# A change to a kernel

A Trainium2 kernel in Tile for eight cores. Each change is traced through the code before it is run; then its result is given, and at the end why.

## The inputs

From the reference program:

~~~python
D_MODEL = 1024
BATCH = 1
SEQ = 1024
DEPTH = 1
HEAD_DIM = 128
HEADS_PER_GROUP = 4
ATTN_PATTERNS = ((128, 1), (512, 4), (2048, 16))
N_ATTN_HEADS = HEADS_PER_GROUP * len(ATTN_PATTERNS)
ATTN_QKV_WIDTH = N_ATTN_HEADS * HEAD_DIM
ATTN_OUT_WIDTH = HEADS_PER_GROUP * HEAD_DIM
FOURIER_GROUPS = 4
FOURIER_GROUP_DIM = 128
FOURIER_WIDTH = FOURIER_GROUPS * FOURIER_GROUP_DIM
N_BRANCHES = 2
IN_WIDTH = 3 * ATTN_QKV_WIDTH + FOURIER_WIDTH + N_BRANCHES * D_MODEL
D_FF = 2752
NUM_BUCKETS = 32
MAX_EXACT = 8
MAX_DISTANCE = 1024
NEG_INF = -1e30
LN_EPS = 1e-5
ALPHA = (2 * DEPTH) ** 0.25
BETA = (8 * DEPTH) ** -0.25
kernel_name = "hybrid_dilated_attn_fnet_macaron_encoder"
_drawn_inputs = setup_float32
def setup_float32(seed: int = 0) -> dict:
    key = jax.random.key(0)
    ks = jax.random.split(key, 20)
    def nrm(k, shape, scale):
        return jax.random.normal(k, shape, jnp.float32) * scale
    D, F = D_MODEL, D_FF
    return {
        "x": nrm(ks[0], (BATCH, SEQ, D), 1.0),
        "ln1_g": 1.0 + nrm(ks[1], (DEPTH, D), 0.02),
        "ln1_b": nrm(ks[2], (DEPTH, D), 0.02),
        "ffn1_w_gate": nrm(ks[3], (DEPTH, D, F), D ** -0.5),
        "ffn1_w_up": nrm(ks[4], (DEPTH, D, F), D ** -0.5),
        "ffn1_w_down": nrm(ks[5], (DEPTH, F, D), F ** -0.5 * BETA),
        "w_in": nrm(ks[6], (DEPTH, D, IN_WIDTH), D ** -0.5),
        "b_in": nrm(ks[7], (DEPTH, IN_WIDTH), 0.02),
        "rel_bias": nrm(ks[8], (NUM_BUCKETS, N_ATTN_HEADS), 0.5),
        "w_proj_attn": nrm(ks[9], (DEPTH, ATTN_OUT_WIDTH, D), ATTN_OUT_WIDTH ** -0.5),
        "w_proj_fourier": nrm(ks[10], (DEPTH, FOURIER_WIDTH, D), FOURIER_WIDTH ** -0.5),
        "w_out": nrm(ks[11], (DEPTH, D, D), D ** -0.5 * BETA),
        "ln2_g": 1.0 + nrm(ks[12], (DEPTH, D), 0.02),
        "ln2_b": nrm(ks[13], (DEPTH, D), 0.02),
        "ffn2_w_gate": nrm(ks[14], (DEPTH, D, F), D ** -0.5),
        "ffn2_w_up": nrm(ks[15], (DEPTH, D, F), D ** -0.5),
        "ffn2_w_down": nrm(ks[16], (DEPTH, F, D), F ** -0.5 * BETA),
        "ln3_g": 1.0 + nrm(ks[17], (DEPTH, D), 0.02),
        "ln3_b": nrm(ks[18], (DEPTH, D), 0.02),
    }
def setup_float32(seed=0):
    import zlib
    import numpy as np
    out = dict(_drawn_inputs(seed))
    spreads = {}
    factors = {'ln1_b': 2.692,
     'b_in': 8.0,
     'rel_bias': 4.519,
     'ln2_g': 2.862,
     'ln2_b': 2.719,
     'ln3_g': 2.875,
     'ln3_b': 2.903}
    for name, (base, spread) in spreads.items():
        noise = np.random.default_rng([zlib.crc32(name.encode()), seed]).standard_normal(out[name].shape)
        drawn = base * np.exp(spread * noise) if base else spread * noise
        out[name] = __import__('jax').numpy.asarray(drawn.astype(out[name].dtype))
    for name, factor in factors.items():
        out[name] = (out[name] * factor).astype(out[name].dtype)
    return out
def setup_inputs():
    return {k: jnp.asarray(v).astype(jnp.bfloat16) for k, v in setup_float32(0).items()}
~~~

## The kernel

This version passes the check below.

~~~python
import math
import numpy as np
import ml_dtypes
import concourse.bass as bass
from concourse import mybir
from concourse.masks import make_identity
BF = mybir.dt.bfloat16
F32 = mybir.dt.float32
AF = mybir.ActivationFunctionType
ALU = mybir.AluOpType
AX = mybir.AxisListType
ALL = ("core_a", "core_b", "hbm")
ALPHA = 2 ** 0.25
EPS = 1e-5
NEG = -1e30
SCALE = 128 ** -0.5
KB = 1024
G8 = [list(range(8))]
def input_shard_spec():
    return {
        "ffn1_w_gate": (None, None, ALL),
        "ffn1_w_up": (None, None, ALL),
        "ffn1_w_down": (None, ALL, None),
    }
def _bucket(rel):
    rel = np.asarray(rel)
    n = np.abs(rel)
    nf = np.maximum(n, 1).astype(np.float32)
    large = 8 + (np.log(nf / np.float32(8)) / np.float32(math.log(128.0)) * np.float32(8)).astype(np.int32)
    large = np.minimum(large, 15)
    return (rel > 0).astype(np.int32) * 16 + np.where(n < 8, n, large)
def _bias_onehot():
    d = np.arange(-256, 256)
    out = np.zeros((2, 33, 10, 512), np.float32)
    for p in range(2):
        for v, u in enumerate((1, 2, 4, 5, 0, 1, 3, 4, 6, 7)):
            if u < 6:
                m = (u % 3) - 1
                off = 4 * d + 2 * m + (0 if u < 3 else 1 - 2 * p)
                ok = np.abs(off) <= 64
                rel = off
            elif u == 6:
                ok = np.abs(d) <= 64
                rel = 4 * d
            else:
                ok = d % 4 == 0
                rel = 16 * (d // 4)
            b = _bucket(rel)
            for i in range(512):
                out[p, b[i] if ok[i] else 32, v, i] = 1.0
    return out.reshape(2, 33, 10 * 512).astype(ml_dtypes.bfloat16)
def _dft_seq():
    out = np.zeros((2, 128, 4, 2, 512), np.float64)
    row = np.arange(128)
    S, h, a, s = np.meshgrid(np.arange(8), np.arange(2), np.arange(16), np.arange(2), indexing="ij")
    base = (512 * h + 64 * S + 4 * a + 2 * s).reshape(-1)
    for p in range(2):
        f = base + p
        for c in range(4):
            n = 4 * row + 2 * (c % 2) + (p if c < 2 else 1 - p)
            ang = 2 * np.pi * ((n[:, None] * f[None, :]) % 1024) / 1024
            out[p, :, c, 0] = np.cos(ang) / 32
            out[p, :, c, 1] = -np.sin(ang) / 32
    return out.reshape(2, 128, 4096).astype(np.float32).astype(ml_dtypes.bfloat16)
def _dft_dim():
    i = np.arange(128)
    ang = 2 * np.pi * ((i[:, None] * i[None, :]) % 128) / 128
    m = np.concatenate([np.cos(ang), np.sin(ang)], 1) / math.sqrt(128)
    return m.astype(np.float32).astype(ml_dtypes.bfloat16)
def kernel(tc, ins, outs):
    nc = tc.nc
    t_oneh = nc.inline_tensor(_bias_onehot(), name="t_oneh")
    t_seq = nc.inline_tensor(_dft_seq(), name="t_seq")
    t_dim = nc.inline_tensor(_dft_dim(), name="t_dim")
    t_flip = nc.inline_tensor(np.eye(128, dtype=np.float32)[::-1].astype(ml_dtypes.bfloat16), name="t_flip")
    t_sgn = nc.inline_tensor(np.repeat(np.array([[1.0], [-1.0]], np.float32), 128, 1).reshape(2, 128, 1), name="t_sgn")
    with (
        tc.sbuf_pool(name="pers", bufs=1) as pers,
        tc.sbuf_pool(name="main", bufs=1) as main,
        tc.psum_pool(name="ps", bufs=8) as pp,
        tc.tile_pool(name="dr", bufs=1, space=bass.MemoryType.DRAM) as dp,
        tc.manual_schedule(),
    ):
        _body(tc, nc, ins, outs, pers, main, pp, dp, t_oneh, t_seq, t_dim, t_flip, t_sgn)
def _body(tc, nc, ins, outs, pers, main, pp, dp, t_oneh, t_seq, t_dim, t_flip, t_sgn):
    x = ins["x"][0]
    w_in = ins["w_in"][0]
    b_in = ins["b_in"][0]
    out = outs[0][0]
    pid = nc.sync.partition_id()
    slot = pid // 2
    par = pid % 2
    vpar = nc.vector.partition_id() % 2
    def M(name, shape, dt, off):
        return main.tile(shape, dt, name=name, offset=int(off * KB))
    def PS(dt=F32, cols=512):
        return pp.tile([128, cols], dt, name="mm", tag="mm")
    recent = []
    def load(out_ap, in_ap, depth=3):
        d = nc.sync.dma_start(out=out_ap, in_=in_ap)
        if len(recent) >= depth:
            tc.add_manual_dep(d.ins, recent[-depth].ins.name,
                              mybir.DependencyInfo(mybir.DependencyClass.Sync, mybir.DependencyReason.DATA),
                              reason="bounded queue")
        recent.append(d)
    xT = M("xT", [128, 8, 1024], BF, 0)
    w1g = M("w1g", [128, 8, 344], BF, 16)
    w1u = M("w1u", [128, 8, 344], BF, 22)
    w1d = M("w1d", [128, 3, 1024], BF, 28)
    aT = M("aT", [128, 3, 2, 4, 128], BF, 34)
    g1v = ins["ffn1_w_gate"][0].rearrange("(k p) f -> p k f", p=128)
    u1v = ins["ffn1_w_up"][0].rearrange("(k p) f -> p k f", p=128)
    for k in range(8):
        nc.sync.dma_start_transpose(out=xT[:, k, 0:512], in_=x[0:512, k * 128:(k + 1) * 128])
        if k < 2:
            nc.scalar.dma_start(out=w1g[:, k, :], in_=g1v[:, k, :])
            nc.scalar.dma_start(out=w1u[:, k, :], in_=u1v[:, k, :])
        elif k % 2 == 0:
            nc.scalar.dma_start(out=w1g[:, k:k + 2, :], in_=g1v[:, k:k + 2, :])
            nc.scalar.dma_start(out=w1u[:, k:k + 2, :], in_=u1v[:, k:k + 2, :])
    for k in range(8):
        nc.sync.dma_start_transpose(out=xT[:, k, 512:1024], in_=x[512:1024, k * 128:(k + 1) * 128])
    d1 = ins["ffn1_w_down"][0]
    load(w1d[:, 0:2, :], d1[0:256].rearrange("(k p) d -> p k d", p=128))
    load(w1d[0:88, 2, :], d1[256:344])
    ident = pers.tile([128, 128], BF, name="ident")
    make_identity(nc, ident[:])
    mhalf = pers.tile([128, 1], F32, name="mhalf")
    nc.gpsimd.memset(mhalf[:], -0.5)
    relb = pers.tile([33, 3], BF, name="relb")
    nc.gpsimd.memset(relb[32:33, :], NEG)
    rows = pers.tile([44, 128], BF, name="rows")
    b_dyn = b_in[0:5120].rearrange("(m s c) -> s m c", s=4, c=128)
    nc.sync.dma_start(out=rows[0:10, :], in_=b_dyn[bass.ds(slot, 1)].rearrange("s m c -> (s m) c"))
    nc.sync.dma_start(out=rows[10:12, :], in_=b_in[5120:7168].rearrange("(r m c) -> r m c", r=8, c=128)[bass.ds(pid, 1)].rearrange("r m c -> (r m) c"))
    for i, nm in enumerate(["ln1_g", "ln1_b", "ln2_g", "ln2_b"]):
        nc.sync.dma_start(out=rows[12 + 8 * i:20 + 8 * i, :], in_=ins[nm][0].rearrange("(m c) -> m c", c=128))
    wq = M("wq", [128, 8, 10, 128], BF, 104)
    wq_src = w_in[:, 0:5120].rearrange("(k p) (m s c) -> s k p m c", p=128, s=4, c=128)
    def load_wq(ks):
        for k in ks:
            for m in (0, 5):
                load(wq[:, k, m:m + 5], wq_src[bass.ds(slot, 1), k, :, m:m + 5].rearrange("s p m c -> (s p) m c"))
    xo = pers.tile([128, 1024], BF, name="xo", tag="z", bufs=2)
    x4 = x.rearrange("(h r a c) d -> r h c a d", h=2, r=8, c=4)
    def load_xo(h):
        for c in range(4):
            nc.sync.dma_start(out=xo[64 * h + 16 * c:64 * h + 16 * c + 16, :], in_=x4[bass.ds(pid, 1), h, c].rearrange("r a d -> (r a) d"))
    load_wq((0,))
    for g in range(3):
        nc.sync.dma_start(out=relb[0:32, g:g + 1], in_=ins["rel_bias"][:, bass.ds(slot + 4 * g, 1)])
    load_wq((1,))
    load_xo(0)
    load_wq((2,))
    oneh = M("oneh", [33, 5120], BF, 144)
    load(oneh[:], t_oneh[bass.ds(par, 1)].rearrange("a p c -> (a p) c"))
    load_wq((3,))
    load_xo(1)
    load_wq((4, 5, 6, 7))
    wg = M("wg", [128, 8, 256], BF, 124)
    load(wg[:], w_in[:, 5120:7168].rearrange("(k p) (r c) -> r p k c", p=128, r=8)[bass.ds(pid, 1)].rearrange("r p k c -> (r p) k c"))
    bvb = pers.tile([128, 3, 128], BF, name="bvb")
    nc.sync.dma_start(out=bvb[:], in_=b_dyn[bass.ds(slot, 1), 6:9, :].broadcast_to((128, 3, 128)))
    sgn = pers.tile([128, 1], F32, name="sgn")
    nc.sync.dma_start(out=sgn[:], in_=t_sgn[bass.ds(par, 1)].rearrange("a p c -> (a p) c"))
    flip = pers.tile([128, 128], BF, name="flip")
    nc.scalar.dma_start(out=flip[:], in_=t_flip[:, :])
    dimm = pers.tile([128, 256], BF, name="dimm")
    nc.scalar.dma_start(out=dimm[:], in_=t_dim[:, :])
    FC = [(0, 128), (128, 128), (256, 88)]
    def act1(h, fc, pg, pu):
        n = FC[fc][1]
        sg = pers.tile([128, 512], BF, name="sg", tag="sg", bufs=3)
        nc.scalar.activation(out=sg[0:n, :], in_=pg[0:n, :], func=AF.Silu)
        nc.vector.tensor_tensor(
            out=aT[0:n, fc, h].rearrange("f c (s a) -> f c s a", a=16),
            in0=pu[0:n, :].rearrange("f (s a c) -> f c s a", a=16, c=4),
            in1=sg[0:n, :].rearrange("f (s a c) -> f c s a", a=16, c=4), op=ALU.mult)
    def up1(ps, w, fc, h, k):
        f0, fn = FC[fc]
        nc.tensor.matmul(ps[0:fn, :], lhsT=w[:, k, f0:f0 + fn], rhs=xT[:, k, 512 * h:512 * h + 512], start=k == 0, stop=k == 7)
    send = [
        [(M("sendA0", [128, 4, 512], BF, 40), 0, 512), (M("sendA1", [128, 4, 512], BF, 44), 512, 512)],
        [(M("sendB0", [128, 4, 512], BF, 48), 0, 512), (M("sendB1", [128, 4, 256], BF, 52), 512, 256), (M("sendB2", [128, 4, 256], BF, 54), 768, 256)],
    ]
    recv = [M(f"recv{i}", [128, 8, 512], BF, 56 + 8 * i) for i in range(2)]
    hall = [M(f"hall{h}", [128, 8, 512], BF, 72 + 8 * h) for h in range(2)]
    h1T = [pers.tile([128, 2, 8, 2, 16], BF, name=f"h1T{h}") for h in range(2)]
    h1R = pers.tile([128, 8, 2, 16, 2, 2], BF, name="h1R")
    xa = pers.tile([128, 1024], F32, name="xa", tag="xa")
    y1 = pers.tile([128, 1024], F32, name="y1", tag="y")
    st1 = pers.tile([128, 4, 6], F32, name="st1", tag="st")
    z1 = pers.tile([128, 1024], BF, name="z1", tag="z", bufs=2)
    vec = pers.tile([128, 44], F32, name="vec")
    qb = pers.tile([128, 3], F32, name="qb")
    gb = pers.tile([128, 2], F32, name="gb")
    ub = pers.tile([128, 1], F32, name="ub")
    bias = M("bias", [128, 4, 1024], BF, 136)
    def params():
        vec_ps = PS(BF, 1024)
        nc.tensor.transpose(vec_ps[:, 0:44], rows[:], ident[0:44, 0:44])
        nc.vector.tensor_copy(out=vec[:], in_=vec_ps[:, 0:44])
        nc.vector.tensor_scalar(out=qb[:], in0=vec[:, 0:3], scalar1=SCALE, scalar2=None, op0=ALU.mult)
        nc.vector.tensor_scalar(out=gb[:], in0=vec[:, 10:12], scalar1=0.5, scalar2=None, op0=ALU.mult)
    def bias_vectors():
        bvec = M("bvec", [3, 10, 512], BF, 92)
        for v in range(10):
            bp = PS()
            nc.tensor.matmul(bp[0:3, :], lhsT=relb[:], rhs=oneh[:, v * 512:(v + 1) * 512], start=True, stop=True)
            nc.scalar.copy(out=bvec[:, v, :], in_=bp[0:3, :])
        dsc = dp.tile([3, 10, 512], BF, name="dsc")
        nc.sync.dma_start(out=dsc[:], in_=bvec[:])
        dbase = dsc[:]
        def toep(dst, head, v, dims, shift):
            ap = [[1, 128]] + dims
            s = bass.AP(tensor=dbase.tensor, offset=dbase.offset + head * 5120 + v * 512 + 129 + shift, ap=ap)
            nc.sync.dma_start(out=dst, in_=s)
        b2 = bias[:].rearrange("p (s h) c -> p h s c", h=2)
        for h in range(2):
            gc, ec = (256, 448) if h == 0 else (320, 256)
            toep(b2[:, h, :, 0:256], 2, 9, [[0, 2], [1, 256]], -128 * h)
            toep(b2[:, h, :, gc:gc + 192], 1, 8, [[0, 2], [1, 192]], -64 * h)
            sh = 128 if h == 0 else -16
            for s in range(2):
                toep(b2[:, h, s, ec:ec + 64].rearrange("p (a b) -> p a b", a=4), 0, 4 * s, [[512, 4], [1, 16]], sh)
                toep(b2[:, h, s, 512:1024].rearrange("p (a b) -> p a b", a=4), 0, 4 * s, [[512, 4], [1, 128]], 0)
    def rstd_of(mv, eps, hp):
        rs = pers.tile([128, 1], F32, name="rs", tag="rs", bufs=2)
        ve = pers.tile([128, 1], F32, name="ve", tag="ve", bufs=2)
        nc.vector.tensor_scalar(out=ve[hp], in0=mv[hp, 1:2], scalar1=eps, scalar2=None, op0=ALU.add)
        nc.gpsimd.tensor_tensor(out=rs[hp], in0=ve[hp], in1=mhalf[hp], op=ALU.pow)
        return rs
    def neg_mean(mv, rs, hp):
        nm = pers.tile([128, 1], F32, name="nm", tag="nm", bufs=2)
        nc.vector.tensor_scalar(out=nm[hp], in0=mv[hp, 0:1], scalar1=rs[hp], scalar2=-1.0, op0=ALU.mult, op1=ALU.mult)
        return nm
    def aggr(st, n, hp):
        mv = pers.tile([128, 2], F32, name="mv", tag="mv", bufs=2)
        nc.vector.bn_aggr(out=mv[hp], in_=st[hp, 0:n, :].rearrange("p a b -> p (a b)"))
        return mv
    def reduce1(h, rv, c0, w, eng):
        hp = slice(64 * h, 64 * h + 64)
        r4 = pers.tile([128, 4, 512], BF, name="r4", tag="r4")
        nc.vector.tensor_tensor(out=r4[hp, :, 0:w], in0=rv[:, 0:4], in1=rv[:, 4:8], op=ALU.add)
        r2 = pers.tile([128, 2, 512], BF, name="r2", tag="r2", bufs=2)
        nc.vector.tensor_tensor(out=r2[hp, :, 0:w], in0=r4[hp, 0:2, 0:w], in1=r4[hp, 2:4, 0:w], op=ALU.add)
        ya = y1[hp, c0:c0 + w]
        eng.tensor_tensor(out=ya, in0=r2[hp, 0, 0:w], in1=xa[hp, c0:c0 + w], op=ALU.add)
        eng.tensor_tensor(out=ya, in0=r2[hp, 1, 0:w], in1=ya, op=ALU.add)
    def stats1(h, c0, w):
        hp = slice(64 * h, 64 * h + 64)
        for c in range(c0, c0 + w, 256):
            nc.vector.bn_stats(out=st1[hp, c // 256, :], in_=y1[hp, c:c + 256])
    def norm1(h):
        hp = slice(64 * h, 64 * h + 64)
        mv = aggr(st1, 4, hp)
        rs = rstd_of(mv, 4 * EPS, hp)
        nm = neg_mean(mv, rs, hp)
        nc.scalar.activation(out=z1[hp, 0:512], in_=y1[hp, 0:512], func=AF.Identity, bias=nm[hp], scale=rs[hp])
        nc.vector.tensor_scalar(out=z1[hp, 512:1024], in0=y1[hp, 512:1024], scalar1=mv[hp, 0:1], scalar2=rs[hp], op0=ALU.subtract, op1=ALU.mult)
    def trans1(h):
        hp = slice(64 * h, 64 * h + 64)
        for u, ks in enumerate(((0, 1, 2), (3, 4, 5, 6, 7))):
            tp = PS(BF, 1024)
            for i, k in enumerate(ks):
                nc.tensor.transpose(tp[:, i * 64:(i + 1) * 64], z1[hp, k * 128:(k + 1) * 128], ident[hp, hp])
            for i, k in enumerate(ks):
                s = tp[:, i * 64:(i + 1) * 64].rearrange("d (s p a) -> d p s a", s=2, p=2)
                if u == 0:
                    nc.scalar.activation(out=h1T[h][:, :, k], in_=s, func=AF.Identity, bias=vec[:, 20 + k:21 + k], scale=vec[:, 12 + k:13 + k])
                else:
                    nc.vector.tensor_scalar(out=h1T[h][:, :, k], in0=s, scalar1=vec[:, 12 + k:13 + k], scalar2=vec[:, 20 + k:21 + k], op0=ALU.mult, op1=ALU.add)
        for p in range(2):
            nc.gpsimd.tensor_copy(out=h1R[:, :, h, :, :, p].rearrange("d k a s -> d k s a"), in_=h1T[h][:, p])
    ownk = [M(f"ownk{h}", [128, 8, 2, 128], BF, 88 + 8 * h) for h in range(2)]
    othk = [M(f"othk{h}", [128, 8, 2, 128], BF, 92 + 8 * h) for h in range(2)]
    def split(h):
        for dst, q in ((ownk[h], vpar), (othk[h], 1 - vpar)):
            nc.vector.tensor_copy(
                out=dst[:].rearrange("d k s (r a) -> d (k s) r a", a=16),
                in_=hall[h][:, :, bass.ds(q * 256, 256)].rearrange("d r (x a) -> d x r a", a=16))
    QT = M("QT", [128, 3, 2, 256], BF, 160)
    KT = M("KT", [128, 4, 2, 256], BF, 163)
    Vo = M("Vo", [128, 2, 2, 384], BF, 167)
    Vx = M("Vx", [128, 2, 2, 128], BF, 170)
    gsend = M("gsend", [128, 8, 2, 2, 2, 16, 2], BF, 152)
    gT = M("gT", [128, 8, 2, 2, 64], BF, 156)
    def proj_T(m, src):
        ps = PS()
        for k in range(8):
            nc.tensor.matmul(ps[:, 0:256], lhsT=wq[:, k, m, :], rhs=src[:, k].rearrange("d s l -> d (s l)"), start=k == 0, stop=k == 7)
        return ps[:, 0:256].rearrange("e (s l) -> e s l", s=2)
    def q_view(a):
        return bass.AP(tensor=a.tensor, offset=a.offset + 127, ap=[list(a.ap[0]), [128, 2], [-1, 128]])
    def QK(h, g):
        nc.scalar.activation(out=QT[:, g, :, 128 * h:128 * h + 128], in_=q_view(proj_T(g, ownk[h])), func=AF.Identity, bias=qb[:, g:g + 1], scale=SCALE)
        nc.scalar.activation(out=KT[:, g, :, 128 * h:128 * h + 128], in_=proj_T(3 + g, ownk[h]), func=AF.Identity, bias=vec[:, 3 + g:4 + g])
    def Kx(h):
        nc.scalar.activation(out=KT[:, 3, :, 128 * h:128 * h + 128], in_=proj_T(3, othk[h]), func=AF.Identity, bias=vec[:, 3:4])
    def V(h, s):
        ps = PS()
        for k in range(8):
            nc.tensor.matmul(ps[:, 0:384], lhsT=ownk[h][:, k, s, :], rhs=wq[:, k, 6:9, :].rearrange("d m c -> d (m c)"), start=k == 0, stop=k == 7)
        nc.vector.tensor_tensor(out=Vo[:, s, h], in0=ps[:, 0:384], in1=bvb[:].rearrange("p a b -> p (a b)"), op=ALU.add)
    def VX(h, s):
        ps = PS()
        for k in range(8):
            nc.tensor.matmul(ps[:, 0:128], lhsT=othk[h][:, k, s, :], rhs=wq[:, k, 6, :], start=k == 0, stop=k == 7)
        nc.vector.tensor_tensor(out=Vx[:, s, h], in0=ps[:, 0:128], in1=bvb[:, 0, :], op=ALU.add)
    def gates(h, i):
        ps = PS()
        for o, src in enumerate((ownk[h], othk[h])):
            for k in range(8):
                nc.tensor.matmul(ps[:, 256 * o:256 * o + 256], lhsT=wg[:, k, 128 * i:128 * i + 128], rhs=src[:, k].rearrange("d s l -> d (s l)"), start=k == 0, stop=k == 7)
        for o in range(2):
            nc.scalar.activation(
                out=gsend[:, :, i, o, h].rearrange("d r a s -> d s r a"),
                in_=ps[:, 256 * o:256 * o + 256].rearrange("d (s r a) -> d s r a", s=2, a=16),
                func=AF.Tanh, bias=gb[:, i:i + 1], scale=0.5)
    VE = [pers.tile([128, 2, 128], BF, name=f"VE{h}") for h in range(2)]
    def edges(h):
        r0 = 0 if h == 0 else 112
        eb = 64 if h == 0 else 0
        for s in range(2):
            nc.sync.dma_start(out=VE[h][eb + 16 * s:eb + 16 * s + 16], in_=Vo[r0:r0 + 16, s, 1 - h, 0:128].unsqueeze(1).broadcast_to((16, 2, 128)))
            nc.sync.dma_start(out=VE[h][eb + 32 + 16 * s:eb + 48 + 16 * s], in_=Vx[r0:r0 + 16, s, 1 - h, :].unsqueeze(1).broadcast_to((16, 2, 128)))
        nc.gpsimd.tensor_copy(out=VE[h][64 * h:64 * h + 64], in_=Vo[64 * h:64 * h + 64, :, 1 - h, 128:256])
    with tc.collective(replica_groups=G8, shared_outs=[t[:] for t in (*recv, *hall)], sems=7) as cc:
        def down1(h, q):
            t, c0, w = send[h][q]
            rv = recv[0][64 * h:64 * h + 64] if c0 == 0 else recv[1][64 * h:64 * h + 64, :, c0 - 512:c0 - 512 + w]
            per = 512 // w
            for c2 in range(4 // per):
                ps = PS()
                for i in range(per):
                    for fc, (f0, fn) in enumerate(FC):
                        nc.tensor.matmul(ps[:, i * w:(i + 1) * w], lhsT=aT[0:fn, fc, h, c2 * per + i, :], rhs=w1d[0:fn, fc, c0:c0 + w], start=fc == 0, stop=fc == 2)
                dst = t[:, c2 * per:(c2 + 1) * per, :].rearrange("p a b -> p (a b)")
                if c2 % 2 == 0:
                    nc.scalar.copy(out=dst, in_=ps[:])
                else:
                    nc.vector.tensor_copy(out=dst, in_=ps[:])
            sem = cc.sems[2 * h + q]
            n = cc.remote_dma_broadcast_einops(rv, t[:], remote_sem=sem, rearrange="R (S a) c f -> S (c a) R f", sizes={"a": 16})
            cc.wait_inc(sem, n, acquire=[rv])
            return lambda eng: reduce1(h, rv, c0, w, eng)
        def gather(h):
            n = cc.remote_dma_broadcast_einops(hall[h][:], h1T[h][:].rearrange("d p k s a -> d (p k s a)"), remote_sem=cc.sems[5 + h], repeat="R p f -> S p R f")
            cc.wait_inc(cc.sems[5 + h], n, acquire=[hall[h][:]])
        pgs = [PS() for _ in range(3)]
        pus = [PS() for _ in range(3)]
        for k in range(8):
            for fc in range(3):
                up1(pgs[fc], w1g, fc, 0, k)
                up1(pus[fc], w1u, fc, 0, k)
        for fc in range(3):
            act1(0, fc, pgs[fc], pus[fc])
        def upB(fc, w):
            ps = PS()
            for k in range(8):
                up1(ps, w, fc, 1, k)
            return ps
        pg = upB(0, w1g)
        rA0 = down1(0, 0)
        rA1 = down1(0, 1)
        params()
        pu = upB(0, w1u)
        nc.scalar.mul(xa[0:64], xo[0:64], 2 * ALPHA)
        rA0(nc.gpsimd)
        act1(1, 0, pg, pu)
        bias_vectors()
        rA1(nc.vector)
        stats1(0, 0, 512)
        stats1(0, 512, 512)
        norm1(0)
        pg = upB(1, w1g)
        pu = upB(1, w1u)
        act1(1, 1, pg, pu)
        trans1(0)
        gather(0)
        pg = upB(2, w1g)
        pu = upB(2, w1u)
        act1(1, 2, pg, pu)
        nc.scalar.mul(xa[64:128], xo[64:128], 2 * ALPHA)
        rB = [down1(1, q) for q in range(3)]
        split(0)
        nc.vector.scalar_tensor_tensor(out=ub[:], in0=sgn[:], scalar=1.0, in1=vec[:, 9:10], op0=ALU.add, op1=ALU.mult)
        rB[0](nc.gpsimd)
        QK(0, 2)
        rB[1](nc.vector)
        QK(0, 1)
        stats1(1, 0, 768)
        rB[2](nc.vector)
        stats1(1, 768, 256)
        norm1(1)
        QK(0, 0)
        V(0, 0)
        trans1(1)
        gather(1)
    wpa = M("wpa", [128, 4, 1024], BF, 0)
    wpf = M("wpf", [128, 4, 1024], BF, 8)
    wo = M("wo", [128, 8, 1024], BF, 16)
    for w, nm in ((wpa, "w_proj_attn"), (wpf, "w_proj_fourier")):
        for i in range(4):
            load(w[:, i], ins[nm][0][128 * i:128 * i + 128])
    for i in range(8):
        load(wo[:, i], ins["w_out"][0][128 * i:128 * i + 128])
    offs = {0: (40, 48, 56), 1: (64, 72, 88), 2: (96, 104, 112), 3: (120, 128, 136), 4: (0, 8, 16), 5: (24, 27, 30)}
    g2 = ins["ffn2_w_gate"][0].rearrange("(k p) f -> p k f", p=128)
    u2 = ins["ffn2_w_up"][0].rearrange("(k p) f -> p k f", p=128)
    d2 = ins["ffn2_w_down"][0]
    W2 = {}
    def load2(gi, what):
        f0 = 512 * gi
        fn = min(512, 2752 - f0)
        j = "gud".index(what)
        if what != "d":
            t = M(f"w2{what}{gi}", [128, 8, fn], BF, offs[gi][j])
            for i in range(4):
                load(t[:, 2 * i:2 * i + 2], (g2, u2)[j][:, 2 * i:2 * i + 2, f0:f0 + fn])
        else:
            t = M(f"w2d{gi}", [128, (fn + 127) // 128, 1024], BF, offs[gi][j])
            if fn == 512:
                for i in range(4):
                    load(t[:, i], d2[f0 + 128 * i:f0 + 128 * i + 128])
            else:
                load(t[:, 0, :], d2[f0:f0 + 128])
                load(t[0:64, 1, :], d2[f0 + 128:f0 + 192])
        W2[gi, what] = t
    V(0, 1)
    Kx(0)
    VX(0, 0)
    VX(0, 1)
    load2(0, "g")
    load2(0, "u")
    edges(1)
    load2(0, "d")
    gates(0, 0)
    gates(0, 1)
    split(1)
    lnb = pers.tile([128, 2, 1024], BF, name="lnb")
    for i, nm in enumerate(["ln3_g", "ln3_b"]):
        load(lnb[:, i, :], ins[nm][0:1, :].broadcast_to((128, 1024)))
    seq = M("seq", [128, 4, 2, 512], BF, 128)
    for i in range(4):
        load(seq[:, i].rearrange("p b c -> p (b c)"), t_seq[bass.ds(par, 1), :, 1024 * i:1024 * i + 1024].rearrange("a p c -> (a p) c"))
    hs = [M(f"hs{i}", [128, 8, 256], BF, 144 + 4 * i) for i in range(2)]
    def make_hs(i):
        v = (ownk, othk)[i]
        f = lambda t: t[:].rearrange("p k s l -> p (k s l)")
        hf = hs[i][:].rearrange("p k l -> p (k l)")
        nc.scalar.mul(hf, f(v[1]), sgn[:])
        nc.vector.tensor_tensor(out=hf, in0=hf, in1=f(v[0]), op=ALU.add)
    QK(1, 2)
    make_hs(0)
    QK(1, 1)
    make_hs(1)
    QK(1, 0)
    Kx(1)
    uT = M("uT", [128, 512], BF, 32)
    ucs = M("ucs", [128, 4, 256], BF, 33)
    asend = M("asend", [128, 8, 2, 16, 2], BF, 35)
    fsend = M("fsend", [128, 8, 64], BF, 36)
    arecv = [M(f"arecv{i}", [128, 8, 64], BF, 37 + i) for i in range(2)]
    HALF = 0.5 / ALPHA
    def four_u():
        ups = PS()
        for i in range(2):
            for k in range(8):
                nc.tensor.matmul(ups[:, 256 * i:256 * i + 256], lhsT=wq[:, k, 9, :], rhs=hs[i][:, k, :], start=k == 0, stop=k == 7)
        nc.scalar.activation(out=uT[:], in_=ups[:], func=AF.Identity, bias=ub[:])
    def four_dim():
        for i in range(2):
            ps = PS()
            for j in range(2):
                c = 2 * i + j
                nc.tensor.matmul(ps[:, 256 * j:256 * j + 256], lhsT=uT[:, c * 128:c * 128 + 128], rhs=dimm[:], start=True, stop=True)
            (nc.vector.tensor_copy if i == 0 else nc.scalar.copy)(out=ucs[:, 2 * i:2 * i + 2].rearrange("p a b -> p (a b)"), in_=ps[:])
    def four_seq():
        fps = PS()
        for c in range(4):
            for j in range(2):
                nc.tensor.matmul(fps[:], lhsT=ucs[:, c, 128 * j:128 * j + 128], rhs=seq[:, c, j, :], start=c == 0 and j == 0, stop=c == 3 and j == 1)
        nc.scalar.mul(fsend[:].rearrange("m r c -> m (r c)"), fps[:], HALF)
    TL = [(0, 0), (1, 0), (0, 1), (1, 1)]
    live = {}
    def scores(t):
        s, h = TL[t]
        q = [QT[:, g, s, 128 * h:128 * h + 128] for g in range(3)]
        pa = PS()
        pb = PS()
        e0 = 128 if h == 0 else 112
        gc, ec = (256, 448) if h == 0 else (320, 256)
        nc.tensor.matmul(pa[:, 0:256], lhsT=q[2], rhs=KT[:, 2, s, :], start=True, stop=True)
        nc.tensor.matmul(pa[:, gc:gc + 192], lhsT=q[1], rhs=KT[:, 1, s, 64 * h:64 * h + 192], start=True, stop=True)
        nc.tensor.matmul(pa[:, ec:ec + 32].rearrange("q (a b) -> q a b", a=2), lhsT=q[0], rhs=KT[:, 0, :, e0:e0 + 16], start=True, stop=True)
        nc.tensor.matmul(pa[:, ec + 32:ec + 64].rearrange("q (a b) -> q a b", a=2), lhsT=q[0], rhs=KT[:, 3, :, e0:e0 + 16], start=True, stop=True)
        nc.tensor.matmul(pb[:, 0:256].rearrange("q (a b) -> q a b", a=2), lhsT=q[0], rhs=KT[:, 0, :, 128 * h:128 * h + 128], start=True, stop=True)
        nc.tensor.matmul(pb[:, 256:512].rearrange("q (a b) -> q a b", a=2), lhsT=q[0], rhs=KT[:, 3, :, 128 * h:128 * h + 128], start=True, stop=True)
        live[t] = (pa, pb)
    def sm1(t):
        s, h = TL[t]
        pa, pb = live[t]
        b = bias[:, 2 * s + h]
        m1 = pers.tile([128, 1], F32, name="m1", tag="m1", bufs=2)
        m2 = pers.tile([128, 1], F32, name="m2", tag="m2", bufs=2)
        nc.vector.tensor_tensor_reduce(out=pa[:], in0=pa[:], in1=b[:, 0:512], scale=1.0, scalar=-3e38, op0=ALU.add, op1=ALU.max, accum_out=m1[:])
        nc.vector.tensor_tensor_reduce(out=pb[:], in0=pb[:], in1=b[:, 512:1024], scale=1.0, scalar=m1[:], op0=ALU.add, op1=ALU.max, accum_out=m2[:])
        nm = pers.tile([128, 1], F32, name="nmx", tag="nmx", bufs=2)
        nc.vector.tensor_scalar(out=nm[:], in0=m2[:], scalar1=-1.0, scalar2=None, op0=ALU.mult)
        P = M(f"P{t}", [128, 1024], BF, 80 + 2 * (t % 2))
        den = pers.tile([128, 2], F32, name="den", tag="den", bufs=2)
        nc.scalar.activation(out=P[:, 0:512], in_=pa[:], func=AF.Exp, bias=nm[:], accum_out=den[:, 0:1])
        nc.scalar.activation(out=P[:, 512:1024], in_=pb[:], func=AF.Exp, bias=nm[:], accum_out=den[:, 1:2])
        live[t] = P, den
    def sm2(t):
        P, den = live[t]
        rd = pers.tile([128, 1], F32, name="rd", tag="rd", bufs=2)
        nc.vector.tensor_tensor(out=rd[:], in0=den[:, 0:1], in1=den[:, 1:2], op=ALU.add)
        nc.vector.reciprocal(out=rd[:], in_=rd[:])
        nc.vector.tensor_scalar(out=P[:], in0=P[:], scalar1=rd[:], scalar2=None, op0=ALU.mult)
        live[t] = P
    def transp(t):
        P = live[t]
        PT = M(f"PT{t}", [128, 1024], BF, 84 + 2 * (t % 2))
        for u in range(2):
            tp = PS(BF, 1024)
            for i in range(4):
                c0 = 512 * u + 128 * i
                nc.tensor.transpose(tp[:, i * 128:(i + 1) * 128], P[:, c0:c0 + 128], flip[:])
            (nc.vector.tensor_copy if u == 0 else nc.scalar.copy)(out=PT[:, 512 * u:512 * u + 512], in_=tp[:, 0:512])
        live[t] = PT
    def pv(t):
        s, h = TL[t]
        PT = live[t]
        ch = [Vo[:, s, 0, 256:384], Vo[:, s, 1, 256:384]]
        ch += [Vo[:, s, 0, 128:256], VE[0][:, s, :]] if h == 0 else [VE[1][:, s, :], Vo[:, s, 1, 128:256]]
        ch += [Vo[:, i, h, 0:128] for i in range(2)] + [Vx[:, i, h, :] for i in range(2)]
        po = PS()
        for i, v in enumerate(ch):
            nc.tensor.matmul(po[:, 0:128], lhsT=v, rhs=PT[:, 128 * i:128 * i + 128], start=i == 0, stop=i == 7)
        nc.scalar.mul(asend[:, :, h, :, s], po[:, 0:128].rearrange("e (r a) -> e r a", a=16), HALF)
    scores(0)
    scores(1)
    sm1(0)
    V(1, 0)
    sm1(1)
    V(1, 1)
    sm2(0)
    VX(1, 0)
    VX(1, 1)
    load2(1, "g")
    edges(0)
    sm2(1)
    transp(0)
    load2(1, "u")
    load2(1, "d")
    with tc.collective(replica_groups=G8, shared_outs=[gT[:], arecv[0][:], arecv[1][:]], sems=3) as cc:
        def exch(i, dst, src):
            n = cc.remote_dma_broadcast_einops(dst, src, remote_sem=cc.sems[i], rearrange="R p S f -> S p R f")
            cc.wait_inc(cc.sems[i], n, acquire=[dst])
        scores(2)
        sm1(2)
        gates(1, 0)
        transp(1)
        pv(0)
        scores(3)
        sm1(3)
        gates(1, 1)
        exch(0, gT[:].rearrange("d r i o x -> d r (i o x)"), gsend[:].rearrange("d r i o h a s -> d r (i o h a s)"))
        sm2(2)
        load2(2, "g")
        pv(1)
        transp(2)
        sm2(3)
        four_u()
        pv(2)
        transp(3)
        four_dim()
        pv(3)
        exch(1, arecv[0][:], asend[:].rearrange("e r h a s -> e r (h a s)"))
        four_seq()
        exch(2, arecv[1][:], fsend[:])
    load2(2, "u")
    load2(2, "d")
    mT = M("mT", [128, 8, 128], BF, 160)
    pr = {}
    def project(b):
        w = (wpa, wpf)[b]
        for c4 in range(2):
            ps = PS()
            for i in range(4):
                c = 4 * c4 + i
                for j in range(4):
                    nc.tensor.matmul(
                        ps[:, i * 128:(i + 1) * 128].rearrange("d (x p) -> d p x", p=2),
                        lhsT=w[:, j, c * 128:(c + 1) * 128], rhs=arecv[b][:, 2 * j:2 * j + 2, :], start=j == 0, stop=j == 3)
            pr[b, c4] = ps
    gN = M("gN", [128, 16, 128], BF, 152)
    for e in range(2):
        for o in range(2):
            eng = nc.gpsimd if e == 0 else nc.vector
            eng.tensor_scalar(
                out=gN[:].rearrange("d (r e i) (x p) -> d e p r i x", e=2, i=2, p=2)[:, e, o ^ e],
                in0=gT[:].rearrange("d (r e) i o x -> d e o r i x", e=2)[:, e, o],
                scalar1=1.0, scalar2=None, op0=ALU.add)
    def gated(b, c4):
        m = M(f"m{b}{c4}", [128, 512], BF, 162 + 2 * b + c4)
        nc.vector.tensor_tensor(out=m[:], in0=pr[b, c4][:], in1=gN[:, 8 * b + 4 * c4:8 * b + 4 * c4 + 4].rearrange("d c x -> d (c x)"), op=ALU.mult)
        return m
    project(0)
    ma = [gated(0, c4) for c4 in range(2)]
    y2 = [PS(), PS()]
    h1Rv = h1R[:].rearrange("d k h a s p -> d k (h a s p)")
    for k in range(8):
        nc.tensor.matmul(y2[k // 4][:, 128 * (k % 4):128 * (k % 4) + 128], lhsT=h1Rv[:, k, :], rhs=ident[:], start=k % 4 == 0, stop=False)
    project(1)
    for c4 in range(2):
        mb = gated(1, c4)
        nc.vector.tensor_tensor(out=mT[:, 4 * c4:4 * c4 + 4].rearrange("p a b -> p (a b)"), in0=ma[c4][:], in1=mb[:], op=ALU.add)
    for cs, dhs in ((range(4), (0,)), (range(4), (1,)), (range(4, 8), (0,)), (range(4, 8), (1,))):
        for c in cs:
            for dh in dhs:
                nc.tensor.matmul(y2[dh][:], lhsT=mT[:, c, :], rhs=wo[:, c, dh * 512:(dh + 1) * 512], start=False, stop=c == 7)
    ALLP = slice(0, 128)
    st2 = pers.tile([128, 4, 6], F32, name="st2", tag="st")
    for dh in range(2):
        nc.vector.bn_stats(out=st2[:, dh, :], in_=y2[dh][:])
    mv2 = aggr(st2, 2, ALLP)
    rs2 = rstd_of(mv2, EPS / ALPHA ** 2, ALLP)
    nm2 = neg_mean(mv2, rs2, ALLP)
    z2 = pers.tile([128, 1024], BF, name="z2", tag="z", bufs=2)
    nc.scalar.activation(out=z2[:, 0:512], in_=y2[0][:], func=AF.Identity, bias=nm2[:], scale=rs2[:])
    nc.vector.tensor_scalar(out=z2[:, 512:1024], in0=y2[1][:], scalar1=mv2[:, 0:1], scalar2=rs2[:], op0=ALU.subtract, op1=ALU.mult)
    h2T = M("h2T", [128, 8, 128], BF, 166)
    for u, ks in enumerate(((0, 1, 2, 3), (4, 5, 6, 7))):
        tp = PS(BF, 1024)
        for i, k in enumerate(ks):
            nc.tensor.transpose(tp[:, i * 128:(i + 1) * 128], z2[:, k * 128:(k + 1) * 128], ident[:])
        for i, k in enumerate(ks):
            s = tp[:, i * 128:(i + 1) * 128]
            if u == 0:
                nc.scalar.activation(out=h2T[:, k, :], in_=s, func=AF.Identity, bias=vec[:, 36 + k:37 + k], scale=vec[:, 28 + k:29 + k])
            else:
                nc.vector.tensor_scalar(out=h2T[:, k, :], in0=s, scalar1=vec[:, 28 + k:29 + k], scalar2=vec[:, 36 + k:37 + k], op0=ALU.mult, op1=ALU.add)
    for gi in (3, 4, 5):
        for what in "gud":
            load2(gi, what)
    a2 = M("a2", [128, 22, 128], BF, 144)
    y3 = [PS(), PS()]
    for k in range(8):
        nc.tensor.matmul(y3[k // 4][:, 128 * (k % 4):128 * (k % 4) + 128], lhsT=h2T[:, k, :], rhs=ident[:], start=k % 4 == 0, stop=False)
    def chunks(gi):
        fn = min(512, 2752 - 512 * gi)
        return [(4 * gi + i, i, min(128, fn - 128 * i)) for i in range((fn + 127) // 128)]
    def up2(gi):
        pss = []
        for what in "gu":
            ps = PS()
            for c, i, n in chunks(gi):
                for k in range(8):
                    nc.tensor.matmul(ps[0:n, i * 128:(i + 1) * 128], lhsT=W2[gi, what][:, k, i * 128:i * 128 + n], rhs=h2T[:, k, :], start=k == 0, stop=k == 7)
            pss.append(ps)
        pg, pu = pss
        for r, c0, c1 in ([(128, 0, 4)] if gi < 5 else [(128, 0, 1), (64, 1, 2)]):
            sg = pers.tile([128, 512], BF, name="sg2", tag="sg", bufs=3)
            nc.scalar.activation(out=sg[0:r, c0 * 128:c1 * 128], in_=pg[0:r, c0 * 128:c1 * 128], func=AF.Silu)
            nc.vector.scalar_tensor_tensor(
                out=a2[0:r, 4 * gi + c0:4 * gi + c1].rearrange("p a b -> p (a b)"),
                in0=pu[0:r, c0 * 128:c1 * 128], scalar=HALF, in1=sg[0:r, c0 * 128:c1 * 128], op0=ALU.mult, op1=ALU.mult)
    def down2(gi, dhs=(0, 1)):
        for c, i, n in chunks(gi):
            for dh in dhs:
                nc.tensor.matmul(y3[dh][:], lhsT=a2[0:n, c, :], rhs=W2[gi, "d"][0:n, i, dh * 512:(dh + 1) * 512], start=False, stop=c == 21)
    for gi in range(6):
        up2(gi)
        if 0 < gi < 5:
            down2(gi - 1)
    for dh in range(2):
        down2(4, (dh,))
        down2(5, (dh,))
    st3 = pers.tile([128, 4, 6], F32, name="st3", tag="st")
    for dh in range(2):
        nc.vector.bn_stats(out=st3[:, dh, :], in_=y3[dh][:])
    mv3 = aggr(st3, 2, ALLP)
    rs3 = rstd_of(mv3, EPS / ALPHA ** 2, ALLP)
    z3 = pers.tile([128, 1024], BF, name="z3", tag="z", bufs=2)
    for dh in range(2):
        cs = slice(512 * dh, 512 * dh + 512)
        tt = pers.tile([128, 512], F32, name="tt", tag="y" if dh == 0 else "xa")
        nc.vector.scalar_tensor_tensor(out=tt[:], in0=y3[dh][:], scalar=mv3[:, 0:1], in1=lnb[:, 0, cs], op0=ALU.subtract, op1=ALU.mult)
        nc.vector.scalar_tensor_tensor(out=z3[:, cs], in0=tt[:], scalar=rs3[:], in1=lnb[:, 1, cs], op0=ALU.mult, op1=ALU.add)
    fin = M("fin", [128, 8, 1024], BF, 40)
    with tc.collective(replica_groups=G8, shared_outs=[fin[:]], sems=1) as cc:
        n = cc.remote_dma_broadcast_einops(fin[:], z3[:], remote_sem=cc.sems[0], repeat="R p f -> S p R f")
        cc.wait_inc(cc.sems[0], n, acquire=[fin[:]])
    ov = out.rearrange("(h r i) d -> h i r d", h=2, r=8)
    for h in range(2):
        nc.sync.dma_start(out=ov[h], in_=fin[64 * h:64 * h + 64])
~~~

## The check

Each version is built for the chip and then run in the instruction-level simulator with its race detector on. The run must end, and the outputs must be finite and agree with the reference within bounds. A version can fail by a data race, a semaphore race, a deadlock, NaN or inf, wrong values, a read of memory that it has not written, or a refusal by the build. The simulator fills memory that was never written with NaN and refuses most reads of bytes that still belong to an earlier tile. Tile gives a tile its slot at its first write; tiles of one tag take their slots in the order in which the code first writes them, while other ready work may be reordered; a deadlock over slots is found when the kernel is built. The race detector takes semaphore waits and drains, with what follows from them, as order. Queue order serves between TensorE's matmuls and transposes, except in the row-tile case below; on another engine it does not order a compute instruction's write after an earlier compute instruction's read, whatever the distance. It also counts as data races, when nothing orders them, two engines on one PSUM bank and 32-partition quadrant, reads included; two matmuls from different row tiles of one tiling mode into one bank and quadrant; and two Pool instructions in which different Q7 cores both read or both write the same 16 partitions, the cores being counted from each operand's start partition. A wait on an engine's compute instruction covers its earlier compute instructions. Most reads of SBUF or PSUM bytes last written under another tensor's name are refused, padding included.

## Change 1, to the kernel above

~~~diff
--- before.py
+++ after.py
@@ -96,12 +96,16 @@
     def PS(dt=F32, cols=512):
         return pp.tile([128, cols], dt, name="mm", tag="mm")
     recent = []
+    SYNC = mybir.DependencyInfo(mybir.DependencyClass.Sync, mybir.DependencyReason.DATA)
+    holds = []
+    def hold(trigger):
+        holds.append(trigger)
     def load(out_ap, in_ap, depth=3):
         d = nc.sync.dma_start(out=out_ap, in_=in_ap)
+        while holds:
+            tc.add_manual_dep(d.ins, holds.pop().ins.name, SYNC, reason="exchange first")
         if len(recent) >= depth:
-            tc.add_manual_dep(d.ins, recent[-depth].ins.name,
-                              mybir.DependencyInfo(mybir.DependencyClass.Sync, mybir.DependencyReason.DATA),
-                              reason="bounded queue")
+            tc.add_manual_dep(d.ins, recent[-depth].ins.name, SYNC, reason="bounded queue")
         recent.append(d)
     xT = M("xT", [128, 8, 1024], BF, 0)
     w1g = M("w1g", [128, 8, 344], BF, 16)
@@ -110,16 +114,18 @@
     aT = M("aT", [128, 3, 2, 4, 128], BF, 34)
     g1v = ins["ffn1_w_gate"][0].rearrange("(k p) f -> p k f", p=128)
     u1v = ins["ffn1_w_up"][0].rearrange("(k p) f -> p k f", p=128)
+    def xt(eng, k, h0, h1):
+        eng.dma_start_transpose(out=xT[:, k, 512 * h0:512 * h1], in_=x[512 * h0:512 * h1, k * 128:(k + 1) * 128])
     for k in range(8):
-        nc.sync.dma_start_transpose(out=xT[:, k, 0:512], in_=x[0:512, k * 128:(k + 1) * 128])
+        xt(nc.sync, k, 0, 1 if k < 4 else 2)
         if k < 2:
             nc.scalar.dma_start(out=w1g[:, k, :], in_=g1v[:, k, :])
             nc.scalar.dma_start(out=w1u[:, k, :], in_=u1v[:, k, :])
         elif k % 2 == 0:
             nc.scalar.dma_start(out=w1g[:, k:k + 2, :], in_=g1v[:, k:k + 2, :])
             nc.scalar.dma_start(out=w1u[:, k:k + 2, :], in_=u1v[:, k:k + 2, :])
-    for k in range(8):
-        nc.sync.dma_start_transpose(out=xT[:, k, 512:1024], in_=x[512:1024, k * 128:(k + 1) * 128])
+    for k in range(4):
+        xt(nc.scalar, k, 1, 2)
     d1 = ins["ffn1_w_down"][0]
     load(w1d[:, 0:2, :], d1[0:256].rearrange("(k p) d -> p k d", p=128))
     load(w1d[0:88, 2, :], d1[256:344])
@@ -203,17 +209,22 @@
         nc.vector.tensor_scalar(out=qb[:], in0=vec[:, 0:3], scalar1=SCALE, scalar2=None, op0=ALU.mult)
         nc.vector.tensor_scalar(out=gb[:], in0=vec[:, 10:12], scalar1=0.5, scalar2=None, op0=ALU.mult)
     def bias_vectors():
-        bvec = M("bvec", [3, 10, 512], BF, 92)
-        for v in range(10):
+        bvec = M("bvec", [128, 3, 512], BF, 92)
+        dsc = dp.tile([3, 12, 512], BF, name="dsc")
+        for b in range(3):
             bp = PS()
-            nc.tensor.matmul(bp[0:3, :], lhsT=relb[:], rhs=oneh[:, v * 512:(v + 1) * 512], start=True, stop=True)
-            nc.scalar.copy(out=bvec[:, v, :], in_=bp[0:3, :])
-        dsc = dp.tile([3, 10, 512], BF, name="dsc")
-        nc.sync.dma_start(out=dsc[:], in_=bvec[:])
+            n = min(4, 10 - 4 * b)
+            for j in range(n):
+                v = 4 * b + j
+                nc.tensor.matmul(bp[32 * j:32 * j + 3, :], lhsT=relb[:], rhs=oneh[:, v * 512:(v + 1) * 512], start=True, stop=True)
+            nc.scalar.copy(out=bvec[0:32 * n - 29, b, :], in_=bp[0:32 * n - 29, :])
+        for j in range(4):
+            n = 3 if j < 2 else 2
+            nc.sync.dma_start(out=dsc[:].rearrange("g (b j) c -> j g b c", j=4)[j, :, 0:n], in_=bvec[32 * j:32 * j + 3, 0:n, :])
         dbase = dsc[:]
         def toep(dst, head, v, dims, shift):
             ap = [[1, 128]] + dims
-            s = bass.AP(tensor=dbase.tensor, offset=dbase.offset + head * 5120 + v * 512 + 129 + shift, ap=ap)
+            s = bass.AP(tensor=dbase.tensor, offset=dbase.offset + head * 6144 + v * 512 + 129 + shift, ap=ap)
             nc.sync.dma_start(out=dst, in_=s)
         b2 = bias[:].rearrange("p (s h) c -> p h s c", h=2)
         for h in range(2):
@@ -322,8 +333,8 @@
         r0 = 0 if h == 0 else 112
         eb = 64 if h == 0 else 0
         for s in range(2):
-            nc.sync.dma_start(out=VE[h][eb + 16 * s:eb + 16 * s + 16], in_=Vo[r0:r0 + 16, s, 1 - h, 0:128].unsqueeze(1).broadcast_to((16, 2, 128)))
-            nc.sync.dma_start(out=VE[h][eb + 32 + 16 * s:eb + 48 + 16 * s], in_=Vx[r0:r0 + 16, s, 1 - h, :].unsqueeze(1).broadcast_to((16, 2, 128)))
+            nc.gpsimd.dma_start(out=VE[h][eb + 16 * s:eb + 16 * s + 16], in_=Vo[r0:r0 + 16, s, 1 - h, 0:128].unsqueeze(1).broadcast_to((16, 2, 128)))
+            nc.gpsimd.dma_start(out=VE[h][eb + 32 + 16 * s:eb + 48 + 16 * s], in_=Vx[r0:r0 + 16, s, 1 - h, :].unsqueeze(1).broadcast_to((16, 2, 128)))
         nc.gpsimd.tensor_copy(out=VE[h][64 * h:64 * h + 64], in_=Vo[64 * h:64 * h + 64, :, 1 - h, 128:256])
     with tc.collective(replica_groups=G8, shared_outs=[t[:] for t in (*recv, *hall)], sems=7) as cc:
         def down1(h, q):
~~~

### Trace

1. The hunks, in order.
- Hunk 1 adds `SYNC`, `holds`, `hold` and a `while holds:` loop in `load`. The bounded-queue dependency now uses `SYNC`.
- Hunk 2 adds `xt`. The sync queue transposes `xT[:, k, 0:512]` for k < 4 and `xT[:, k, 0:1024]` for k ≥ 4.
- Hunk 2 also moves the second-half transposes for k = 0..3 to the scalar queue and drops those for k = 4..7.
- Hunk 3 rewrites `bias_vectors`: `bvec` becomes [128, 3, 512] bf16 at 92 KiB, and `dsc` becomes [3, 12, 512]. Three PSUM tiles of tag "mm" replace ten, each with up to four matmuls and one copy. Four DMAs write `dsc`, and the head stride in `toep` goes from 5120 to 6144.
- Hunk 4 moves the four DMAs of `edges` from `nc.sync` to `nc.gpsimd`.

2. Hunk 1. No printed line calls `hold`, so `holds` stays empty and the `while` body never runs. `SYNC` has the same class and reason as the inline object it replaces. The dependency edges of `load` are unchanged.

3. Hunk 2, coverage of `xT`.
- k = 0: sync writes columns 0:512, and scalar writes 512:1024.
- k = 3: the same split.
- k = 4 and k = 7: `xt(nc.sync, k, 0, 2)` writes 0:1024 from `x[0:1024, 128k:128k+128]`.
- `up1` reads `xT[:, k, 512 * h:512 * h + 512]` for h = 0, 1, and every such block has exactly one writer under the name `xT`.
- Operands: bf16, destination in SBUF, issued from SP or ACT. The Trainium skill, "DMA: Bandwidth & Descriptors", allows the plain transpose from those two queues, for 2-byte types, into SBUF. All three conditions hold.

4. Are there two transposing streams at once? The same page warns that transposes from SP and from ACT in flight together corrupt each other unless the later stream waits for the earlier one's full completion. Tile serializes transposing DMAs on different streams and against remote sends. The scalar transposes depend on the sync transposes, which depend on nothing earlier, so no cycle forms. Whether that serialization also applies under `tc.manual_schedule()` is not in the printed lines. The two streams write disjoint bytes, so no overlap of memory arises here.

5. Hunk 3, the matmuls. `n = min(4, 10 - 4 * b)` gives 4, 4, 2.
- b = 0: v = 0..3 go to partitions 0:3, 32:35, 64:67, 96:99.
- b = 1: v = 4..7 go to the same partitions of a new tile.
- b = 2: v = 8, 9 go to partitions 0:3 and 32:35.
- `relb` is [33, 3], so each matmul has three output partitions and 512 fp32 columns, one bank.
- All operands start at SBUF partition 0, so there is one row tile, and the outputs start at 0/32/64/96, one column tile each.
- Does `start=True` on j = 1 spoil j = 0? The Trainium skill, "PSUM — Partial Sum Buffer", says the first-matmul flag clears bits, not data, and only in the quadrants written. Each j owns a quadrant and nothing accumulates, so the four results stand.

6. Hunk 3, the copy: `nc.scalar.copy(out=bvec[0:32 * n - 29, b, :], in_=bp[0:32 * n - 29, :])`.
- For n = 4 the range is partitions 0:99. For n = 2 it is 0:35.
- Written by the matmuls of step 5 at b = 0: 12 partitions out of 99. Partitions 3:32, 35:64 and 67:96 have no writer under this `bp`, because the only lines that write `bp` are the matmuls into `bp[32 * j:32 * j + 3, :]`. There is no memset.
- The PSUM page cited in step 5 adds that on the inactive partitions of a written quadrant the data stay untouched.
- Before the change the copy read `bp[0:3, :]`, exactly what was written.

7. What do those 87 partitions hold? PSUM tiles of tag "mm" (8 slots) first written before `bias_vectors()`:
- `pgs` and `pus`: 6 tiles.
- `pg` of `upB(0, w1g)`: 1, total 7.
- `down1(0, 0)`: w = 512, per = 1, 4 tiles, total 11.
- `down1(0, 1)`: 4 more, total 15.
- `vec_ps` in `params`: 16.
- `pu` of `upB(0, w1u)`: 17.

The first `bp` is the 18th tile on 8 banks, so it most likely takes a bank that an earlier tile has used. Those tiles wrote 128 partitions, or 88 for `fc = 2`, or 128 partitions by 44 bf16 columns for `vec_ps`. In a reused bank, partitions 3:32 still carry an earlier tile's bytes, or never-written bytes where that tile wrote less. The check refuses most reads of bytes that still belong to an earlier tile. The copy at b = 0 makes such a read, whichever slot Tile hands out. That the garbage rows of `bvec` are never sent on does not help, since the read itself is what is refused.

8. Hunk 3, the DMAs to `dsc`. The view `"g (b j) c -> j g b c"` with j = 4 puts vector v = 4b + j at row v of head g.
- j = 0: b = 0..2, rows 0, 4, 8, source `bvec[0:3, 0:3, :]`.
- j = 1: rows 1, 5, 9, source `bvec[32:35, 0:3, :]`, where b = 2 is covered by the copy of 0:35.
- j = 2: rows 2, 6, source `bvec[64:67, 0:2, :]`.
- j = 3: rows 3, 7, source `bvec[96:99, 0:2, :]`.

Rows 0..9 are written, and rows 10 and 11 are not. Only good partitions of `bvec` are read.

9. `toep` with stride 6144 = 12 × 512, which matches the new `dsc`.
- Head 2, v = 9, h = 0: the last offset in the row is 129 + 127 + 255 = 511, inside row 9.
- At h = 1 the first offset is 129 − 128 = 1.
- Head 1, v = 8: at most 129 + 127 + 191 = 447.
- Head 0, v = 4s + 0..3, shift 128: 129 + 128 + 127 + 15 = 399. The wide form reaches 129 + 127 + 127 = 383.

No read touches rows 10 or 11.

10. Space of `bvec`: 3 × 512 × 2 = 3072 bytes at 92 to 95 KiB, down from 10 KiB. It overlaps `othk0` (92 to 96 KiB), which `split(0)` writes later and in full, as a separate tile that Tile orders after the four DMA reads. PSUM pressure falls from ten tiles to three.

11. Hunk 4. The `edges` DMAs are plain bf16 SBUF-to-SBUF copies with a broadcast source, which the GpSimd queue may issue.
- h = 1: the DMAs write `VE[1]` partitions 0:64, and the Pool copy writes 64:128.
- h = 0: the DMAs write 64:128, and the copy writes 0:64.
- The ranges are disjoint, and `pv` reads all 128 partitions after them through Tile's dependencies.
- Descriptors number 16 × 2 per DMA. The neighbour on the Pool queue is the copy, which reads `Vo` columns 128:256 while the DMAs read 0:128.

12. Weighing. The certain fault is the copy of steps 6 and 7: it reads 87 PSUM partitions that `bp` never wrote, on every schedule, during the first collective. Possible but unsupported by a printed line are a build refusal of the output at partition 96 or of the 1024-row transpose, and a race report on the two transpose streams of step 4; these would come earlier. An untouched bank is unlikely, given the count of 17 earlier tiles. The forecast is a refused read of PSUM bytes that belong to an earlier tile, at the first `nc.scalar.copy` in `bias_vectors`.

Verdict before the run: it reads memory that it has not written, or goes out of bounds (chance of passing: 7 in 100).

### Result

The version read memory that it had not written, or went out of bounds.

~~~text
concourse.bass_interp.WorkerFailure: Worker process crashed during simulation: 1 (exit code 1), 2 (exit code 1), 3 (exit code 1), 4 (exit code 1), 5 (exit code 1), 6 (exit code 1), 7 (exit code 1), 8 (exit code 1)
Worker 1 raised RuntimeError: Attempt to read data for psum tensor mm_375 (id: 18) accessed memory that's potentially conflicting with
- mm_320 (line 97, id: 11)
(The other workers' errors are in this exception's `raised`, and on stderr.)
~~~

## Trying a fix

Steps 6 and 7 found it: mm_375 (id 18) is likely their 18th tile, the first `bp`; mm_320 (id 11) is the earlier tile whose bytes the copy reads. A repair must write partitions 0:99; widening `relb` to 32 columns does so and keeps three copies.

~~~diff
--- before.py
+++ after.py
@@ -134,5 +134,6 @@
     mhalf = pers.tile([128, 1], F32, name="mhalf")
     nc.gpsimd.memset(mhalf[:], -0.5)
-    relb = pers.tile([33, 3], BF, name="relb")
+    relb = pers.tile([33, 32], BF, name="relb")
+    nc.gpsimd.memset(relb[0:32, 3:32], 0.0)
     nc.gpsimd.memset(relb[32:33, :], NEG)
     rows = pers.tile([44, 128], BF, name="rows")
@@ -217,5 +218,5 @@
             for j in range(n):
                 v = 4 * b + j
-                nc.tensor.matmul(bp[32 * j:32 * j + 3, :], lhsT=relb[:], rhs=oneh[:, v * 512:(v + 1) * 512], start=True, stop=True)
+                nc.tensor.matmul(bp[32 * j:32 * j + 32, :], lhsT=relb[:], rhs=oneh[:, v * 512:(v + 1) * 512], start=True, stop=True)
             nc.scalar.copy(out=bvec[0:32 * n - 29, b, :], in_=bp[0:32 * n - 29, :])
         for j in range(4):
~~~

Each matmul now fills its quadrant, so both copy ranges, 0:99 and 0:35, are written under `bp`. The padding is finite and never leaves `bvec`. The two memsets touch disjoint partitions, and the zeroed columns miss the three DMA columns. `relb` grows from 6 to 64 bytes per partition. The remaining risk is a later fault in the `dsc` DMAs or the moved `edges` DMAs. Chance of passing: 85 in 100.

The patched version passed the check.

The run confirms that full quadrants end the refused read with the packing kept; the version was not run on a chip. The patch cures the fault: matmuls now write every byte that the copy reads, with no copy added. It costs 29 more columns of `relb`, 58 bytes per partition. It changes no value that the DMAs send on, so it mends what the check refuses and no output that a chip would get wrong. "A repair must write partitions 0:99" is too strong: separate copies of the written partitions would also serve. No other printed place shows the slip.

## Why change 1 failed

The deciding rule is the check's: most reads of bytes that still belong to an earlier tile are refused, that of a `nc.scalar.copy` among them, whether or not the values are used later. The earlier kernel was safe because each copy took `bp[0:3, :]`, the partitions its matmul had just written.

Only the checker objects: the Trainium skill, "PSUM — Partial Sum Buffer", says unwritten bytes keep old data and stay readable, and the DMAs send on only `bvec[32 * j:32 * j + 3, 0:n, :]`, so the stale rows reach no output.

The trace in hindsight. Steps 6 and 7 decided it, and their finding holds. Step 7 inferred the bank reuse from its count, and the message confirms it. Its words "whichever slot Tile hands out" rest on that count, which makes an untouched bank unlikely, as step 12 says.

Step 4 left one point open: serialization under `tc.manual_schedule()`. The doubts of step 12 are settled for the check: the build accepted the output at partition 96 and the 1024-row transposes, and the patched version keeps both transpose streams without a report. That does not show whether those streams overlap on a chip.

To carry over. When several narrow matmul outputs are packed into one PSUM tile and evacuated by a single copy, list the partitions and columns the matmuls write and compare them with the copy's range; any gap with no other writer under that tile is a read of an earlier tile's bytes or of bytes never written.
